# A change to a kernel

A Trainium2 kernel in raw Bass. Each change is traced through the code before it is run; then its result is given, and at the end why.

## The inputs

From the reference program:

~~~python
D_MODEL = 1024
BATCH = 1
SEQ = 256
DEPTH = 2
CHUNK = 64
Q_BLOCK = 128
ROPE_THETA = 500000.0
NORM_EPS = 1e-6
N_MIXERS = 2
DA_HEADS = 8
DA_HEAD_DIM = D_MODEL // (2 * DA_HEADS)
DA_ROT = DA_HEAD_DIM // 4
MLA_HEADS = 16
MLA_Q_RANK = 384
MLA_KV_RANK = 256
MLA_NOPE = 64
MLA_ROPE = 32
MLA_V = 64
FFN_HIDDEN = 2816
CONV_WIDTH = 3
N_DA_LAYERS = (DEPTH + N_MIXERS - 1) // N_MIXERS
N_MLA_LAYERS = DEPTH // N_MIXERS
N_CONV_LAYERS = (DEPTH + N_MIXERS - 1) // N_MIXERS
N_ATTN_LAYERS = DEPTH // N_MIXERS
N_HEADS = 16
N_KV_HEADS = 4
HEAD_DIM = D_MODEL // N_HEADS
GROUP = N_HEADS // N_KV_HEADS
WINDOW = 128
BLOCK = 128
NEG_INF = -1e30
N_BUCKETS = 32
MAX_DISTANCE = 128
PEER_HEADS = 8
N_KEYS = 128
N_EXPERTS = N_KEYS * N_KEYS
PEER_TOPK = 16
QUERY_DIM = 256
SUB_DIM = QUERY_DIM // 2
PEER_CHUNK = 128
RMS_EPS = 1e-6
_drawn_inputs = setup_inputs
def setup_inputs(seed=0):
    out = dict(first_inputs(seed))
    for name, value in second_inputs(seed + 1).items():
        if name != "x":
            out[name + "_2"] = value
    return out
def setup_inputs(seed=0):
    import zlib
    import numpy as np
    out = dict(_drawn_inputs(seed))
    spreads = {}
    factors = {'attn_norm_g': 2.85,
     'ffn_norm_g': 4.421,
     'da_subln_g': 4.836,
     'mla_q_norm_g': 8.0,
     'mla_kv_norm_g': 8.0,
     'ffn_conv_b': 4.578,
     'final_norm_g': 4.127,
     'attn_norm_g_2': 8.0,
     'attn_sink_2': 8.0,
     'rel_bias_2': 8.0,
     'ffn_norm_g_2': 8.0,
     'peer_w_q_2': 3.814,
     'peer_subkeys_2': 3.816,
     'peer_u_2': 4.225,
     'peer_v_2': 3.794,
     'final_norm_g_2': 2.879}
    for name, (base, spread) in spreads.items():
        noise = np.random.default_rng([zlib.crc32(name.encode()), seed]).standard_normal(out[name].shape)
        drawn = base * np.exp(spread * noise) if base else spread * noise
        out[name] = __import__('jax').numpy.asarray(drawn.astype(out[name].dtype))
    for name, factor in factors.items():
        out[name] = (out[name] * factor).astype(out[name].dtype)
    return out
~~~

## The kernel

This version passes the check below. Parts that the changes do not touch are left out, as marked.

~~~python
from contextlib import ExitStack
import numpy as np
import concourse.bass as bass
from concourse import mybir
ALU = mybir.AluOpType
ACT = mybir.ActivationFunctionType
AX = mybir.AxisListType
F32 = mybir.dt.float32
F32R = mybir.dt.float32r
U32 = mybir.dt.uint32
P = 128
T = 256
TT = T // P
D = 1024
KD = D // P
# ... lines 16 to 84 left out
IN_X = TT * D // T
def program(nc, I, consts, hot, laid_columns, laid_rows, out):
# ... lines 87 to 134 left out
    with ExitStack() as ctx:
# ... lines 136 to 147 left out
        X = sb("X", [P, TT, D])
# ... lines 149 to 172 left out
        aside = nc.dram_tensor("x_aside", [P, TT, D], F32, kind="Internal").ap()
        dtab = nc.dram_tensor("rel_bias_table", [GQA_H, 512], F32, kind="Internal").ap()
        def view(start, *dims):
            n = 1
            for d in dims:
                n *= d
            a = arena[:, start:start + n]
            if len(dims) == 1:
                return a
            names = "abcd"[:len(dims)]
            return a.rearrange("p (" + " ".join(names) + ") -> p " + " ".join(names),
                               **{k: d for k, d in zip(names[1:], dims[1:])})
# ... lines 185 to 200 left out
        def S(name):
            if name not in sems:
                sems[name] = ctx.enter_context(nc.semaphore(name))
            return sems[name]
# ... lines 205 to 211 left out
        XS = view(30720, TT, D)
# ... lines 213 to 217 left out
        fing = view(26000, D)
        lam_sum = small[:, 0:2]
        lamt = small[:, 240:248]
        neg_lam = small[:, 4:5]
        ss = small[:, 8:16]
        rstd = small[:, 16:24]
        sinks = small[:, 24:40]
        neg_sinks = small[:, 40:56]
        subg = small[:, 56:57]
        nmax = small[:, 64:96].rearrange("p (s t) -> p s t", t=TT)
        twice = small[:, 96:128].rearrange("p (s t) -> p s t", t=TT)
        den = small[:, 96:128]
        rden = small[:, 128:160].rearrange("p (s t) -> p s t", t=TT)
        sink_e = small[:, 160:192]
        sst = small[:, 192:208]
        rst = small[:, 208:224]
        rst_root = small[:, 64:80]
        minus1 = small[:, 6:7]
        class Att:
            pass
        da = Att()
        da.name, da.nsub, da.nheads, da.e = "da", 2 * DA_H, DA_H, 2 * DA_DH
        da.scale = DA_DH ** -0.5
        da.nqt, da.nkt, da.rows = DA_H, DA_H, P
        qkv = view(0, TT, 3 * D)
        da.qsrc = lambda t, j: qkv[:, t, j * P:(j + 1) * P]
        da.ksrc = lambda t, j: qkv[:, t, D + j * P:D + (j + 1) * P]
        vda = view(24576, TT, DA_H, 2 * DA_DH + 1)
        da.v = lambda t, h: vda[:, t, h, :]
        da.qT, da.kT = view(6144, DA_H, T), [view(8192, DA_H, T), view(10240, DA_H, T)]
# ... lines 248 to 255 stand in the diff
        mla.scale = MLA_DQK ** -0.5
        mla.nqt, mla.nkt, mla.rows = MLA_H, MLA_H, MLA_DQK
        proj = view(0, TT, MLA_IN)
        mq = view(1344, TT, MLA_H, MLA_DQK)
        mv = view(26944, TT, MLA_H, MLA_V + 1)
        mk = view(6464, TT, MLA_H, MLA_DQK)
        mla.qsrc = lambda t, j: mq[:, t, j, :]
        mla.ksrc = lambda t, j: mk[:, t, j, :]
        mla.v = lambda t, h: mv[:, t, h, :]
# ... lines 265 to 271 stand in the diff
        mla.ktmp = view(23872 + 1100, 2, TT, MLA_ROPE // 2)
        gqa = Att()
        gqa.name, gqa.nsub, gqa.nheads, gqa.e = "gqa", GQA_H, GQA_H, GQA_DH
        gqa.scale = GQA_DH ** -0.5
        gqa.nqt, gqa.nkt, gqa.rows = GQA_H // 2, GQA_KV, P
        gqkv = view(0, TT, (GQA_H + 2 * GQA_KV) * GQA_DH)
        kdup = view(3072, TT, GQA_KV, 2, GQA_DH)
        gqa.qsrc = lambda t, j: gqkv[:, t, j * P:(j + 1) * P]
# ... lines 280 to 286 stand in the diff
        gqa.place = lambda s: (s // 2, s // 4, s % 2)
        gbias = view(15360, 3, GQA_H, P)
        for a in (da, mla, gqa):
            a.ring = a.PT.shape[1]
            a.need = (lambda s: s) if a is mla else (lambda s: s // 2)
        for a in (da, mla):
            a.segs = [(0, 0, P), (1, P, T)]
            a.blocks = [(0, 0, 0), (1, 0, P), (1, 1, T)]
        gqa.segs = [(0, 0, T), (1, T, T)]
        gqa.blocks = [(0, 0, 0), (0, 1, P), (1, 0, T), (1, 1, T + P)]
        def new_pairs(a, s):
            last = a.need(min(s + 2, a.nsub - 1))
            return range(0 if s == 0 else a.need(min(s + 1, a.nsub - 1)) + 1, last + 1)
        def sums_at(t, s):
            q = t * 16 + s
            return q // 7, (q % 7) * 65
        def sums_in(b):
            n = min(7, 2 * 16 - 7 * b)
            return 7 * b, n, PS[:, b, 0:n * 65].rearrange("p (q e) -> p q e", e=65)
        rq = view(0, 16, T)
        rsc = view(4096, TT, 16, P)
        rsc2 = view(8192, TT, 16, P)
        skT = view(14336, 16, P)
        sv = view(16384, TT, 16, TOPK)
        si = view(16896, TT, 16, TOPK)
        sif = view(17408, TT, 16, TOPK)
        cand = view(17920, TT, PH, CAND)
        cand2 = view(22016, TT, PH, CAND)
        tv = view(26112, TT, PH, TOPK)
        tp = view(26368, TT, PH, TOPK)
        tpf = view(26624, TT, PH, TOPK)
# ... lines 318 to 350 left out
        def _(pe):
# ... lines 352 to 487 left out
            def attention(a, groups):
# ... lines 489 to 498 left out
                def pair(j):
                    free = [(aq, j + 1)] + ([(ak, len(a.kT) * (j + 1))] if j < a.nkt else [])
                    b = aux((nm, "qk", j), free, bank())
                    for t in range(TT):
                        i = pe.transpose(PS[0:a.rows, b, t * P:(t + 1) * P], a.qsrc(t, j), ident)
                        o = PS[0:a.rows, b, T + t * P:T + (t + 1) * P]
                        if j < a.nkt and a is gqa:
# ... lines 506 to 509 left out
                def scores(s):
                    qt, kt, c2 = a.place(s)
                    b = aux((nm, "s", s), [(am, 2 * s + 2)], bank())
                    pe.wait_ge(aq, qt + 1)
                    pe.wait_ge(ak, len(a.kT) * (kt + 1))
                    for t, c, n in a.segs:
                        i = pe.matmul(PS[:, b, c:c + n], a.qT[0:a.rows, qt, t * P:(t + 1) * P], a.kT[c2][0:a.rows, kt, 0:n],
                                      start=True, stop=True)
                    i.then_inc(aux_full, 1)
                def turn_weights(s):
                    pe.wait_ge(aw, s + 1)
                    b = aux((nm, "p", s), [(ap, s + 1)], bank())
                    for n, (_, _, c) in enumerate(a.blocks):
                        i = pe.transpose(PS[:, b, n * P:(n + 1) * P], a.S[:, s, c:c + P], ident)
                    i.then_inc(aux_full, 1)
                def values(s):
                    pe.wait_ge(ap, s + 1)
                    h = s // 2 if a is da else s
                    if a is da and s % 2 == 0 and h >= 2:
                        pe.wait_ge(S("da_o_read"), 2 * (h - 1))
                    for t in range(TT):
                        ks = [(n, kt) for n, (qt, kt, _) in enumerate(a.blocks) if qt == t]
                        b, c = (2 * (h % 2) + t, (s % 2) * (a.e + 1)) if a is da else sums_at(t, s)
                        for n, kt in ks:
                            i = pe.matmul(PS[:, b, c:c + a.e + 1], a.PT[:, s % a.ring, n * P:(n + 1) * P], a.v(kt, h),
                                          start=(kt == 0), stop=(n == ks[-1][0]))
                    i.then_inc(av, 1)
                if a is gqa:
                    b = aux((nm, "v"), [(S("v_turned"), 1)], bank())
                    for t in range(TT):
# ... lines 540 to 553 stand in the diff
                            pe.wait_ge(S("v_turned"), 1)
# ... lines 555 to 562 stand in the diff
            def peer(layer):
                B, G0 = plan[f"peer{layer}"]
                a0 = layer * P
                h_summed, a_made = S("h_summed"), S("a_made")
                h0 = (P - LEAD) * layer - LEAD
                def hidden(i, ex=0, exa=0):
                    n = u_block(layer, i)
                    pe.wait_ge(lo_made, made(n) + ex)
                    if i >= LEAD + 2:
                        pe.wait_ge(h_summed, h0 + i - 1 + exa)
                    elif layer:
                        pe.wait_ge(h_summed, P - LEAD)
                    s = n % RING
                    for k in range(KD):
                        if i == LEAD and k % 2 == 0:
                            pe.wait_ge(S("x_low"), 4 * layer + k // 2 + 1)
                        w = slice(k * P, (k + 1) * P)
                        both = PS[:, 6 + i % 2, :].rearrange("p (c t) -> p c t", c=2)
                        pe.matmul(both, hi[:, s, w], xx[:, :, k, :], start=k == 0, stop=False)
                        m = pe.matmul(both[:, 0, :], lo[:, s, w], xh[:, k, :], start=False, stop=k == KD - 1)
                    m.then_inc(split_used, 1)
                def values(i, ex=0, exa=0):
                    n = v_block(layer, i)
                    pe.wait_ge(lo_made, made(n) + ex)
                    pe.wait_ge(a_made, a0 + i + 1 + exa)
                    s = n % RING
                    for t in range(TT):
                        for h in range(2):
                            ts = slice(t * P, (t + 1) * P)
                            w = slice(h * 512, (h + 1) * 512)
                            m = mm3(PS[:, 2 * ((G0 + h) % 2) + t, :], Ah[:, i % 2, ts], Al[:, i % 2, ts],
                                    hi[:, s, w], lo[:, s, w], i == 0, i == P - 1)
                            if i == P - 1 and not (t and h):
                                m.then_inc(part_summed, 1)
                    m.then_inc(split_used, 1)
# ... lines 598 to 601 left out
                for i in range(4):
                    values(i)
                with pe.Fori(0, (LEAD - 6) // 4, 1) as it:
                    for i in range(4, 8):
                        values(i, it * 4, it * 4)
                values(LEAD - 2)
                for i in (LEAD, LEAD + 1):
                    hidden(i)
                    values(i - 1)
                with pe.Fori(0, (P - LEAD - 2) // 4, 1) as it:
                    for i in range(LEAD + 2, LEAD + 6):
                        hidden(i, it * 8, it * 4)
                        values(i - 1, it * 8, it * 4)
                values(P - 1)
# ... lines 616 to 713 left out
            turn("oda", lambda t, k: da.O[:, t, k * P:(k + 1) * P])
# ... lines 715 to 750 left out
            attention(mla, (G0, G0 + 1))
            acc_free[G0 - 2] = acc_free[G0 - 1] = [(S("mla_o_read"), 5)]
            pe.wait_ge(S("mla_o_made2"), 2)
            turn("omla", lambda t, k: mla.O[:, t, k * P:(k + 1) * P])
# ... lines 755 to 765 left out
            for layer in range(2):
                if layer:
# ... lines 768 to 771 left out
                    attention(gqa, (G0, G0 + 1))
                    acc_free[G0 - 2] = acc_free[G0 - 1] = [(S("gqa_o_read"), 5)]
                    pe.wait_ge(S("gqa_o_made2"), 2)
                    turn("ogqa", lambda t, k: gqa.O[:, t, k * P:(k + 1) * P])
# ... lines 776 to 781 left out
        def _(act):
# ... lines 783 to 794 left out
            def turned(name, gain, first=0):
                base, kcs = xt[name]
                for k in range(kcs):
# ... lines 798 to 802 left out
                    cp.activation(xh[:, first + k, :], PS[:, b, (k % 2) * T:(k % 2 + 1) * T], ACT.Copy,
                                  scale=sc).then_inc(xt_hi, 1)
            def norm(name, gain=None):
                i, adds, j = norms[name]
                def scale(t):
                    act.wait_ge(S("rstd_made"), 2 * i + t + 1)
                    cp.activation(XS[:, t, 512:D], X[:, t, 512:D], ACT.Copy, scale=rstd[:, t:t + 1]).then_inc(xs_made, 1)
                def root(t):
                    act.wait_ge(ms_made, 2 * i + t + 1)
                    cp.activation(ss[:, 6 + t:7 + t], ss[:, 4 + t:5 + t], ACT.Sqrt).then_inc(rt_made, 1)
                whole = name not in ("f0", "f1") + BEHIND
                if not adds:
                    act.wait_ge(S("set_up"), 1)
                cp.activation(small[:, 58:59], ss[:, 4:5], ACT.Sqrt)
                for q, (t, w) in enumerate(quarters):
                    if adds:
                        act.wait_ge(x_new, adds - 3 + q)
                    elif q % 2 == 0:
                        act.wait_ge(S(f"x_in{t}"), 16)
                    cp.activation(XS[:, t, w], X[:, t, w], ACT.Square, scale=D ** -0.5,
                                  accum_out=ss[:, q:q + 1]).then_inc(sq_made, 1)
                    if q == (2 if name in ("n6", "f1") else 1):
                        root(0)
                    if q == 2 and whole:
                        scale(0)
                if name in BEHIND:
                    turned(name, gain)
                    root(1)
                    return
                root(1)
                if whole:
                    scale(1)
                if gain is not None:
                    turned(name, gain)
            def rows_copy(name, g, G0, size, dst, bank_ex=0, ex=0):
                cp.copy(dst(0), PS[:, 2 * (G0 % 2), 0:size]).then_inc(S("copied_act"), 1)
            def attention(a):
                nm = a.name
# ... lines 841 to 850 stand in the diff
                        cp.activation(a.S[:, s, c:c + w], a.S[:, s, c:c + w], ACT.Tanh, scale=-1.0,
                                      bias=nmax[:, s, t:t + 1]).then_inc(S(f"{nm}_tanh_made"), 1)
                def probs(s):
                    act.wait_ge(aux_full, aux_at[(nm, "p", s)])
                    if s >= a.ring:
                        act.wait_ge(S(f"{nm}_values_made"), s - a.ring + 1)
                    cp.activation(a.PT[:, s % a.ring, 0:w_all], PS[:, aux_bank[(nm, "p", s)], 0:w_all], ACT.Square,
                                  scale=0.5, bias=minus1).then_inc(S(f"{nm}_pT_made"), 1)
                if a is gqa:
                    act.wait_ge(aux_full, aux_at[(nm, "v")])
# ... lines 861 to 867 stand in the diff
                            act.wait_ge(S(f"{nm}_kT_made"), len(a.kT) * (j + 1))
                        cp.activation(a.qT[0:a.rows, j, :], PS[0:a.rows, aux_bank[(nm, "qk", j)], 0:T], ACT.Copy,
# ... lines 870 to 884 stand in the diff
                        cp.activation(sink_e, sink_e, ACT.Tanh).then_inc(S("sink_tanh"), 1)
                    if a is gqa and s == a.nsub + 1:
                        act.wait_ge(S("sink_recip"), 1)
                        cp.activation(sink_e, sink_e, ACT.Square, scale=2.0, bias=minus1).then_inc(S("sink_exp"), 1)
                splits_to(plan[f"{nm}_wo"][0] + AHEAD)
                if a is da:
                    act.wait_ge(S("da_ms_made"), 1)
                    cp.activation(rst_root, sst, ACT.Sqrt).then_inc(S("da_rt_made"), 1)
            def after(B):
                act.wait_ge(split_used, B)
            def load(dst, src):
                act.dma_start(dst, src).then_inc(params_in, 16)
            load(con[:, P:], consts[:, P:])
            load(lamv, laid_rows[:, 0:4 * DA_DH].rearrange("o (k d) -> o k d", d=DA_DH).to_broadcast([P, 4, DA_DH]))
            load(sinks, laid_rows[:, 4 * DA_DH:].to_broadcast([P, GQA_H]))
            load(subg, I["da_subln_g"].rearrange("l (p o) -> p (l o)", o=1))
            load(hotv[0:BUCKETS + 1, :], hot[:, 0:512])
            load(relv[0:BUCKETS, :], I["rel_bias_2"])
            load(relv[BUCKETS:BUCKETS + 1, :], hot[BUCKETS:BUCKETS + 1, 512:])
            act.wait_ge(S("columns_in"), 16)
            norm("n0", G_ATTN)
            splits_to(1)
            act.wait_ge(S("rstd_made"), 1)
            B, G0 = plan["da_qkv"]
            def qkv_copy(g, it=0):
                ex = it * 2
                act.wait_ge(split_used, B + 4 * g + 4 + ex * 4)
                src = PS[:, 2 * ((G0 + g) % 2), :]
                if g >= 4:
                    cp.activation(vda[:, 0, 4 * g - 16:4 * g - 12, 0:2 * DA_DH],
                                  src.rearrange("p (h e) -> p h e", e=2 * DA_DH), ACT.Copy,
                                  scale=rstd[:, 0:1]).then_inc(S("copied_act"), 1)
                else:
                    cp.activation(qkv[:, 0, bass.ds(g * 512 + ex * 512, 512)], src, ACT.Copy,
                                  scale=rstd[:, 0:1]).then_inc(S("copied_act"), 1)
# ... lines 920 to 936 left out
            def ffn(layer, nm, gain):
# ... lines 938 to 941 left out
                def conv_a(g, it=0):
                    act.wait_ge(split_used, B + 4 * g + 4 + it * 8)
                    for n in range(4):
                        col = (2 * g + n if n < 2 else FT + 2 * g + n - 2) + it * 4
                        cp.activation(cbuf[:, g % 2, n, :], PS[:, 2 * ((G0 + g) % 2) + n // 2, (n % 2) * T:(n % 2 + 1) * T],
                                      ACT.Identity, scale=pT[:, bass.ds(W + 4 * FT + col, 1)],
                                      bias=pT[:, bass.ds(W + 6 * FT + col, 1)]).then_inc(S("conv_a"), 1)
                def silu(g, it=0):
                    act.wait_ge(S("conv_made"), 4 * (base + g) + 4 + it * 8)
                    cp.activation(sil[:, g % 2, :], cbuf[:, g % 2, 0:2, :].rearrange("p a b -> p (a b)"),
                                  ACT.Tanh, scale=0.5).then_inc(S("silu_made"), 1)
# ... lines 953 to 976 left out
            def rows_linear(name, groups, dst, after=(), normed=None):
# ... lines 978 to 984 left out
                def copy(g):
# ... lines 986 to 990 left out
                    else:
                        act.wait_ge(S("rstd_made"), 2 * norms[normed][0] + 1)
                        cp.activation(o, ps, ACT.Copy, scale=rstd[:, 0:1]).then_inc(S("copied_act"), 1)
# ... lines 994 to 1001 left out
            def squares(x, c0, c1):
                act.wait_ge(S("copied_dve"), copies + x + 1)
                act.wait_ge(S("copied_act"), copies + x + 1)
                for t in range(TT):
                    cp.activation(XS[:, t, c0:c1], proj[:, t, c0:c1], ACT.Square,
# ... lines 1007 to 1030 left out
            attention(mla)
# ... lines 1032 to 1038 left out
            for g in range(6):
# ... lines 1040 to 1045 left out
                elif g < 4:
                    act.wait_ge(S("mix_u"), g - 1)
                    for k in range(4 * (g - 2), 4 * (g - 1)):
                        cp.activation(cvZ[:, k, :], cvU[:, k, :], ACT.Copy,
                                      scale=pT[:, W_CONV2 + KD + k:W_CONV2 + KD + k + 1]).then_inc(S("mix_z"), 1)
# ... lines 1051 to 1055 left out
            def routing(layer):
# ... lines 1057 to 1082 left out
                cp.activation(tv, tv, ACT.Tanh, scale=0.25).then_inc(S("weights_tanh"), 1)
# ... lines 1084 to 1086 left out
                cp.activation(tv, tv, ACT.Square, scale=2.0, bias=minus1).then_inc(S("weights_exp"), 1)
# ... lines 1088 to 1145 left out
            attention(gqa)
# ... lines 1147 to 1153 left out
            for n, (t, w) in enumerate(((0, slice(0, D)),) + tuple(quarters[2:])):
# ... lines 1155 to 1158 left out
        def _(dve):
# ... lines 1160 to 1176 left out
            def rsqrt(ms, root, out, tmp):
# ... lines 1178 to 1180 left out
                return V.scalar_tensor_tensor(out, tmp, 1.5, out, ALU.add, ALU.mult)
            def exp_small(x, n, ni, r, p):
                link(V.tensor_scalar(x, x, -87.0, 88.0, ALU.max, ALU.min))
                link(V.tensor_scalar(n, x, 1.0 / float(np.log(2.0)), 12582912.0, ALU.mult, ALU.add))
                link(V.tensor_scalar(n, n, 12582912.0, None, ALU.subtract))
                link(V.scalar_tensor_tensor(r, n, -0.693359375, x, ALU.mult, ALU.add))
                link(V.scalar_tensor_tensor(r, n, 2.12194440054690583e-4, r, ALU.mult, ALU.add))
# ... lines 1188 to 1191 left out
                for k in range(7, 0, -1):
                    link(V.scalar_tensor_tensor(p, p, terms[k], r, ALU.add, ALU.mult))
                link(V.tensor_scalar(p, p, 1.0, None, ALU.add))
                link(V.tensor_scalar(n, n, 127.0, None, ALU.add))
# ... lines 1196 to 1216 left out
            def mean(name, t):
                i, adds, j = norms[name]
                dve.wait_ge(sq_made, 4 * i + 2 * t + 2)
                V.tensor_scalar(ss[:, 4 + t:5 + t], ss[:, 2 * t:2 * t + 1], ss[:, 2 * t + 1:2 * t + 2], EPS, ALU.add,
                                ALU.add).then_inc(ms_made, 1)
# ... lines 1222 to 1225 left out
            def scaled(name, t):
                i, adds, j = norms[name]
                dve.wait_ge(S("rstd_made"), 2 * i + t + 1)
                if name in ("f0", "f1"):
                    dve.wait_ge(S("gain_in"), 16 if name == "f0" else 32)
                    to, made = (X, x_new) if name == "f0" else (XS, S("final_made"))
                    for w in ((slice(0, 512), slice(512, D)) if t else (slice(0, D),)):
# ... lines 1233 to 1243 left out
            def add_x(name, B_end, then, gain):
# ... lines 1245 to 1247 left out
                for q, (t, w) in enumerate(quarters):
# ... lines 1249 to 1255 left out
                    V.tensor_tensor(X[:, t, w], X[:, t, w], PS[:, 2 * ((G0 + q % 2) % 2) + t, :], ALU.add).then_inc(x_new, 1)
# ... lines 1257 to 1268 left out
                scaled(then, 1)
                if gain is not None:
                    turned(then, gain)
            def wide(name, n, then, gain):
                splits_to(plan[name][0] + n + 2)
                add_x(name, plan[name][0] + n, then, gain)
            def rope(x1, x2, cos, sin, t1, t2, o1=None, o2=None):
                last([V.tensor_tensor(t1, x1, sin, ALU.mult), V.tensor_tensor(t2, x2, sin, ALU.mult)])
                o1, o2 = (x1 if o1 is None else o1), (x2 if o2 is None else o2)
                last([V.tensor_tensor(o1, x1, cos, ALU.mult), V.tensor_tensor(o2, x2, cos, ALU.mult)])
                last([V.tensor_tensor(o1, o1, t2, ALU.subtract), V.tensor_tensor(o2, o2, t1, ALU.add)])
            def clear_keys(a):
                v = vda if a is da else vback
                last([V.memset(a.kT[0][P // 2:P, :, :], 0.0), V.memset(a.kT[1][0:P // 2, :, :], 0.0),
                      V.memset(v[:, :, :, a.e:a.e + 1], 1.0)])
            def attention(a):
                nm = a.name
                cols = a.segs[-1][1] + a.segs[-1][2]
                def largest(s):
                    dve.wait_ge(aux_full, aux_at[(nm, "s", s)])
                    b = aux_bank[(nm, "s", s)]
                    if a is gqa and s % 4 == 0:
                        dve.wait_ge(S(f"bias_in{s // 4}"), 48)
                    for t, c, w in a.segs:
                        extra = gbias[:, 1 - t:3 - t, s, :] if a is gqa else mask[:, 2 * P - w:2 * P].unsqueeze(1)
                        k = w // P if a is gqa else 1
                        V.tensor_tensor_reduce(a.S[:, s, c:c + w].rearrange("p (k n) -> p k n", k=k),
                                               PS[:, b, c:c + w].rearrange("p (k n) -> p k n", k=k), extra, -1.0,
                                               neg_sinks[:, s:s + 1] if a is gqa else 3.0e38, ALU.add, ALU.min,
                                               nmax[:, s, t:t + 1]).then_inc(S(f"{nm}_max_made"), 1)
                def begin(s):
# ... lines 1300 to 1310 stand in the diff
                    o = PS[:, b:b + 2, 0:2 * (a.e + 1)].rearrange("p t (c e) -> p t c e", c=2)
                    link(V.reciprocal(rden[:, 2 * h:2 * h + 2, :].rearrange("p c t -> p t c"), o[:, :, :, a.e]))
                    link(V.tensor_scalar(rden[:, 2 * h + 1, :], rden[:, 2 * h + 1, :], neg_lam, None, ALU.mult))
                    last([V.tensor_scalar(da.otmp[:, t, :], o[:, t, 0, 0:a.e], rden[:, 2 * h, t:t + 1], None, ALU.mult) for t in range(TT)])
# ... lines 1315 to 1321 stand in the diff
                            n = a.rows // len(a.kT)
# ... lines 1323 to 1336 stand in the diff
                                    ALU.add).then_inc(S("sink_diff"), 1)
                    dve.wait_ge(S("sink_tanh"), 1)
                    link(V.tensor_scalar(sink_e, sink_e, -1.0, 1.0, ALU.mult, ALU.add))
                    V.reciprocal(sink_e, sink_e).then_inc(S("sink_recip"), 1)
                oview = a.O.rearrange("p t (h e) -> p t h e", e=a.e)
                if a is da:
                    dve.wait_ge(S("da_sq_made"), 2 * DA_H)
                    V.tensor_scalar(sst, sst, 1.0 / (2 * DA_DH), EPS, ALU.mult, ALU.add).then_inc(S("da_ms_made"), 1)
                    dve.wait_ge(S("da_rt_made"), 1)
                    link(rsqrt(sst, rst_root, rst, small[:, 240:256]))
                    for t in range(TT):
                        r = rst[:, t * DA_H:(t + 1) * DA_H].unsqueeze(2).to_broadcast([P, DA_H, a.e])
                        V.tensor_tensor(oview[:, t], oview[:, t], r, ALU.mult).then_inc(S("da_o_made2"), 1)
                    splits_to(plan["da_wo"][0] + 1)
                    return
                dve.wait_ge(S(f"{nm}_values_made"), a.nsub)
                parts = [sums_in(b) for b in range(5)]
                inv = rden.rearrange("p s t -> p (s t)")
                if a is gqa:
                    dve.wait_ge(S("sink_exp"), 1)
                    last([V.tensor_tensor(den[:, q:q + n], o[:, :, a.e], sink_e[:, q:q + n], ALU.add) for q, n, o in parts])
                    link(V.reciprocal(inv, den))
                else:
                    last([V.reciprocal(inv[:, q:q + n], o[:, :, a.e]) for q, n, o in parts])
                for q, n, o in parts:
                    cuts = [q] + [x for x in (16,) if q < x < q + n] + [q + n]
                    for x0, x1 in zip(cuts, cuts[1:]):
                        i = V.tensor_tensor(oview[:, x0 // 16, x0 % 16:x0 % 16 + x1 - x0, :], o[:, x0 - q:x1 - q, 0:a.e],
                                            inv[:, x0:x1].unsqueeze(2).to_broadcast([P, x1 - x0, a.e]), ALU.mult)
                    i.then_inc(S(f"{nm}_o_read"), 1)
# ... lines 1367 to 1393 left out
            link(V.tensor_reduce(lam_sum, lamp, AX.X, ALU.add))
# ... lines 1395 to 1399 left out
            link(V.tensor_scalar(neg_lam, neg_lam, -LAMBDA_INIT, None, ALU.add))
            splits_to(4)
            heads = qkv[:, :, 0:2 * D].rearrange("p t (x g d) -> p t x g d", x=2, d=DA_DH)
# ... lines 1403 to 1427 left out
            def ffn(layer):
# ... lines 1429 to 1431 left out
                def conv(g, back, it=0):
                    tap = 2 - back
                    dve.wait_ge(S("conv_a") if back == 1 else S("conv_b"), 4 * (base + g) + 4 + it * 8)
                    for n in range(4):
# ... lines 1436 to 1438 left out
                        i = V.scalar_tensor_tensor(c, u, pT[:, bass.ds(W + tap * 2 * FT + col, 1)], c, ALU.mult, ALU.add)
                        i.then_inc(S("conv_b") if back == 1 else S("conv_made"), 1)
                def prod_out(g, it=0):
# ... lines 1442 to 1444 left out
                    V.scalar_tensor_tensor(sil[:, g % 2, :], sil[:, g % 2, :], 1.0, gate, ALU.add, ALU.mult).then_inc(S("gate_made"), 1)
# ... lines 1446 to 1496 left out
            def scaled_part(x, c0, c1):
                m = slice(2 * x, 2 * x + 2)
                dve.wait_ge(S("mla_sq"), 2 * x + 2)
                V.tensor_scalar(sst[:, m], sst[:, m], 1.0 / (c1 - c0), EPS, ALU.mult, ALU.add).then_inc(S("mla_ms"), 1)
# ... lines 1501 to 1518 left out
            for t in range(TT):
                cos = con[:, C_MCOS + t * R:C_MCOS + (t + 1) * R]
                sin = con[:, C_MSIN + t * R:C_MSIN + (t + 1) * R]
                rope(proj[:, t, c0:c0 + R], proj[:, t, c0 + R:c0 + 2 * R], cos, sin, mla.ktmp[:, 0, t], mla.ktmp[:, 1, t],
                     mla.kpe[:, t, 0:R], mla.kpe[:, t, R:2 * R])
            for t in range(TT):
                link(V.tensor_copy(mk[:, t, :, MLA_NOPE:MLA_DQK], mla.kpe[:, t, :].unsqueeze(1).to_broadcast([P, MLA_H, MLA_ROPE])))
# ... lines 1526 to 1531 left out
            def rope_q(t):
# ... lines 1533 to 1536 left out
                rope(mq[:, t, :, MLA_NOPE:MLA_NOPE + R], mq[:, t, :, MLA_NOPE + R:MLA_DQK], cos, sin,
                     mla.tmp[:, 0, t], mla.tmp[:, 1, t])
# ... lines 1539 to 1552 left out
            attention(mla)
# ... lines 1554 to 1559 left out
            for g in range(6):
# ... lines 1561 to 1565 left out
                if g in (2, 3):
# ... lines 1567 to 1574 left out
                    last([V.scalar_tensor_tensor(cvZ[:, k, 1:T], cvU[:, k, 0:T - 1], pT[:, W_CONV2 + k:W_CONV2 + k + 1],
                                                 cvZ[:, k, 1:T], ALU.mult, ALU.add) for k in ks])
                    last([V.scalar_tensor_tensor(cvZ[:, k, 0:T - 1], cvU[:, k, 1:T], pT[:, W_CONV2 + 2 * KD + k:W_CONV2 + 2 * KD + k + 1],
                                                 cvZ[:, k, 0:T - 1], ALU.mult, ALU.add) for k in ks])
# ... lines 1579 to 1587 left out
            def routing(layer):
# ... lines 1589 to 1617 left out
                for t in range(TT):
                    halves = sv[:, t].rearrange("p (h c) k -> p h c k", c=2)
                    n = WHOLE * TOPK
                    for lo_a, hi_a, nb, c0 in ((0, WHOLE, TOPK, 0), (WHOLE, TOPK, CUT, n)):
                        na = hi_a - lo_a
                        dst = cand[:, t, :, c0:c0 + na * nb].rearrange("p h (a b) -> p h a b", a=na)
                        ins = V.tensor_tensor(dst, halves[:, :, 0, lo_a:hi_a].unsqueeze(3).to_broadcast([P, PH, na, nb]),
                                              halves[:, :, 1, 0:nb].unsqueeze(2).to_broadcast([P, PH, na, nb]), ALU.add)
# ... lines 1626 to 1636 left out
                for r, step_p, first in ((ra, TOPK, 0), (rb, CUT, WHOLE * TOPK - WHOLE * CUT)):
                    link(V.tensor_scalar(r, tpf, 1.0 / step_p, -first / step_p - (step_p - 1) / (2.0 * step_p), ALU.mult, ALU.add))
                    link(V.tensor_scalar(r, r, whole, None, ALU.add))
                    link(V.tensor_scalar(r, r, whole, None, ALU.subtract))
                link(V.tensor_tensor(ra, ra, rb, ALU.max))
                link(V.tensor_scalar(rows_end[:, 0], ra, float(CUT), float(WHOLE * TOPK - WHOLE * CUT), ALU.mult, ALU.add))
# ... lines 1643 to 1646 left out
                for c in range(2):
# ... lines 1648 to 1654 left out
                    V.tensor_reduce(sel[:, c].rearrange("p t k -> p (t k)"), seltmp[c].rearrange("p g k m -> p (g k) m"),
                                    AX.X, ALU.add).then_inc(S("sel_made"), 1)
                    dve.wait_ge(S("sel_made"), 3 * layer + c + 1)
                dve.wait_ge(S("weights_tanh"), layer + 1)
                link(V.tensor_scalar(tv, tv, -1.0, 1.0, ALU.mult, ALU.add))
# ... lines 1660 to 1662 left out
                last([V.tensor_reduce(wsum, tv, AX.X, ALU.add)])
# ... lines 1664 to 1691 left out
            def peer(layer):
# ... lines 1693 to 1715 left out
                def add_parts(i, ex=0):
                    dve.wait_ge(split_used, u_block(layer, i) + 1 + 2 * ex)
                    dve.wait_ge(S("a_made"), P * layer + i - 1 + ex)
                    V.tensor_reduce(gl[:, i % 2, :], PS[:, 6 + i % 2, :].rearrange("p (c t) -> p t c", c=2), AX.X,
                                    ALU.add).then_inc(S("h_summed"), 1)
# ... lines 1721 to 1725 left out
                        add_parts(LEAD + x, it * 2)
                        split(M + p0 + 2 * x, BLK, it * 4)
                        split(M + p0 + 2 * x + 1, BLK, it * 4)
                add_parts(P - 2)
                split(B + 2 * P - 1)
                add_parts(P - 1)
                nxt[0] = B + 2 * P
                if layer == 0:
                    splits_to(B + 2 * P + 2)
                add_x(f"peer{layer}", B + 2 * P, *(("f1", None) if layer else ("n6", G_ATTN2)))
            routing(0)
            peer(0)
            clear_keys(gqa)
            rows_linear("gqa_qkv", [([2] * 4, 512, 0)] * 3, lambda t, g: gqkv[:, t, g * 512:(g + 1) * 512], (), "n6")
            dve.wait_ge(S("copied_act"), tcopies["gqa_qkv"] + 3)
            dve.wait_ge(S("copied_dve"), tcopies["gqa_qkv"] + 3)
            last([V.tensor_copy(kdup[:, t], gqkv[:, t, D:D + GQA_KV * GQA_DH].rearrange("p (g d) -> p g d", d=GQA_DH)
                                .unsqueeze(2).to_broadcast([P, GQA_KV, 2, GQA_DH])) for t in range(TT)])
            V.tensor_copy(small[:, 5:6], neg_lam).then_inc(S("gqa_rows_ready"), 1)
            attention(gqa)
            turned("ogqa", None)
            wide("gqa_wo", 8, "n7", G_FFN2 + KD)
            routing(1)
            peer(1)
        @block.gpsimd
        def _(pool):
            def attention(a):
                cols = a.segs[-1][1] + a.segs[-1][2]
                def double(s):
                    pool.wait_ge(S(f"{a.name}_max_made"), 2 * s + 2)
# ... lines 1756 to 1762 stand in the diff
                    if s + 1 < a.nsub:
                        double(s + 1)
                    plus_one(s)
            attention(da)
            attention(mla)
            for layer in range(2):
                if layer:
                    attention(gqa)
                a0 = layer * P
                pool.wait_ge(split_used, plan[f"wq{layer}"][0] + 16)
                for n in range(4):
                    w = slice(2 * n, 2 * n + 2)
                    nc.gpsimd.tensor_tensor(xw[:, w, :], xl[:, w, :].bitcast(F32), xh[:, w, :].bitcast(F32),
                                            ALU.add).then_inc(S("x_whole"), 1)
                pool.wait_ge(S("places_made"), layer + 1)
                st = seltmp[1]
                for m in range(DVE_KEYS, TOPK):
                    nc.gpsimd.tensor_scalar(st[:, :, :, m], tijf[:, 1].rearrange("p t h k -> p (t h) k"), float(m), None,
                                            ALU.is_equal).then_inc(S("keys_compared"), 1)
                pool.wait_ge(S("keys_compared"), (TOPK - DVE_KEYS) * (layer + 1))
                keys = sif.rearrange("p t (h c) k -> p (t h) c k", c=2)[:, :, 1, DVE_KEYS:]
                nc.gpsimd.tensor_tensor(st[:, :, :, DVE_KEYS:], st[:, :, :, DVE_KEYS:],
                                        keys.unsqueeze(2).to_broadcast([P, TT * PH, TOPK, TOPK - DVE_KEYS]),
                                        ALU.mult).then_inc(S("keys_picked"), 1)
                def lead_low(i, ex=0):
                    pool.wait_ge(S("lead_high"), LEAD * layer + i + 1 + ex)
                    if i >= 2:
                        pool.wait_ge(split_used, v_block(layer, i - 2) + 1 + ex)
                    g = G[:, bass.ds(i + ex, 1), :].rearrange("p a b -> p (a b)")
                    nc.gpsimd.tensor_tensor(Al[:, i % 2, :], g, Ah[:, i % 2, :].bitcast(F32), ALU.subtract).then_inc(S("a_made"), 1)
# ... lines 1793 to 1812 left out
        def _(sp):
# ... lines 1814 to 1855 left out
            def even(name, w, groups, cols=None):
                B = plan[name][0]
                w = tiles(w)
                for g in range(groups):
                    c = 512 * (g if cols is None else cols[g])
# ... lines 1861 to 1883 left out
            sp.dma_start(fing, I["final_norm_g"].unsqueeze(0).to_broadcast([P, D])).then_inc(S("gain_in"), 16)
# ... lines 1885 to 1923 left out
            sp.dma_start(fing, I["final_norm_g_2"].unsqueeze(0).to_broadcast([P, D])).then_inc(S("gain_in"), 16)
# ... lines 1925 to 1933 left out
def kernel(**inputs):
# ... lines 1935 to 1937 left out
    arrays, I = {}, {}
    for name in _INS:
# ... lines 1940 to 1942 left out
        if name == "peer_u_2":
            a = a.reshape(2, P, P, KD, P).transpose(0, 1, 4, 3, 2).reshape(2, P * P, D)
# ... lines 1945 to 1948 left out
        I[name] = nc.dram_tensor("in_" + name, a.shape, mybir.dt.from_np(a.dtype), kind="ExternalInput").ap()
# ... lines 1950 to 1961 left out
    out = nc.dram_tensor("out", (1, T, D), F32, kind="ExternalOutput").ap()
# ... lines 1963 to 1965 left out
~~~

## The check

Each version is built for the chip and then run in the instruction-level simulator with its race detector on. The run must end, and the outputs must be finite and agree with the reference within bounds. A version can fail by a data race, a semaphore race, a deadlock, NaN or inf, wrong values, a read of memory that it has not written, or a refusal by the build. The simulator fills memory that was never written with NaN and refuses most reads of bytes that still belong to an earlier tile. The race detector takes semaphore waits and drains, with what follows from them, as order. Queue order serves between TensorE's matmuls and transposes, except in the row-tile case below; on another engine it does not order a compute instruction's write after an earlier compute instruction's read, whatever the distance. It also counts as data races, when nothing orders them, two engines on one PSUM bank and 32-partition quadrant, reads included; two matmuls from different row tiles of one tiling mode into one bank and quadrant; and two Pool instructions in which different Q7 cores both read or both write the same 16 partitions, the cores being counted from each operand's start partition. A wait on an engine's compute instruction covers its earlier compute instructions. Most reads of SBUF or PSUM bytes last written under another tensor's name are refused, padding included.

## Change 1, to the kernel above

~~~diff
--- before.py
+++ after.py
@@ -248,8 +248,8 @@
         da.S, da.PT = view(12288, 16, 384), view(18432, 4, 384)
         da.O = qkv[:, :, 0:D]
         da.place = lambda s: (s // 2, s // 2, s % 2)
-        da.sq = view(19968, TT, D)
-        da.hb, da.otmp = view(22528, 4, 384), view(24064, TT, P)
+        da.sq = view(19968, TT, D // 2)
+        da.hb, da.otmp = view(21504, 5, 384), view(24064, TT, P)
         da.tmp = view(21504, 2, TT, 32, DA_ROT // 2)
         mla = Att()
         mla.name, mla.nsub, mla.nheads, mla.e = "mla", MLA_H, MLA_H, MLA_V
@@ -265,7 +265,7 @@
         mla.qT, mla.kT = view(9536, MLA_H, T), [view(13632, MLA_H, T)]
         mla.S, mla.PT = view(17728, 16, 384), view(23872, 8, 384)
         mla.O = view(1344, TT, D)
-        mla.hb = view(30016, 4, 384)
+        mla.hb = view(30016, 5, 384)
         mla.place = lambda s: (s, s, 0)
         mla.tmp = view(23872, 2, TT, MLA_H, MLA_ROPE // 2)
         mla.kpe = view(23872 + 1024, TT, MLA_ROPE)
@@ -280,7 +280,7 @@
         gqa.ksrc = lambda t, j: kdup[:, t, j, :, :].rearrange("p c d -> p (c d)")
         vback = view(27648, TT, GQA_KV, GQA_DH + 1)
         gqa.v = lambda t, h: vback[:, t, h // 4, :]
-        gqa.hb = view(25600, 4, 512)
+        gqa.hb = view(29200, 5, 512)
         gqa.qT, gqa.kT = view(4096, 8, T), [view(6144, 4, T), view(28176, 4, T)]
         gqa.S, gqa.PT = view(7168, 16, 512), view(23552, 4, 512)
         gqa.O = gqkv[:, :, 0:D]
@@ -540,14 +540,14 @@
                         i = pe.matmul(PS[:, b, t * T:(t + 1) * T], anti,
                                       gqkv[:, t, (GQA_H + GQA_KV) * GQA_DH:(GQA_H + 2 * GQA_KV) * GQA_DH], start=True, stop=True)
                     i.then_inc(aux_full, 1)
-                for s in range(a.nsub + 6):
+                for s in range(a.nsub + 7):
                     for j in new_pairs(a, s) if s < a.nsub else ():
                         pair(j)
                     if s < a.nsub:
                         scores(s)
-                    if 0 <= s - 4 < a.nsub:
-                        turn_weights(s - 4)
-                    if s == 6:
+                    if 0 <= s - 5 < a.nsub:
+                        turn_weights(s - 5)
+                    if s == 7:
                         for g in groups:
                             acc_ready(g)
                         if a is gqa:
@@ -555,8 +555,8 @@
                         if a is da:
                             pe.wait_ge(S("copied_act"), 6)
                             pe.wait_ge(S("copied_dve"), 6)
-                    if s >= 6:
-                        values(s - 6)
+                    if s >= 7:
+                        values(s - 7)
                 ao = S(f"{nm}_o_read")
                 acc_free[groups[-1]] = acc_free[groups[-1] - 1] = [(ao, 2 * DA_H if a is da else 5)]
                 bank_free[4] = [(ao, 2 * DA_H if a is da else 5)]
@@ -841,10 +841,10 @@
                 w_all = P * len(a.blocks)
                 def soft(s):
                     act.wait_ge(S(f"{nm}_twice_made"), s + 1)
-                    if s >= 4:
-                        act.wait_ge(S(f"{nm}_w_made"), s - 3)
+                    if s >= 5:
+                        act.wait_ge(S(f"{nm}_w_made"), s - 4)
                     for t, c, w in a.segs:
-                        cp.activation(a.hb[:, s % 4, c:c + w], a.S[:, s, c:c + w], ACT.Exp, scale=-2.0,
+                        cp.activation(a.hb[:, s % 5, c:c + w], a.S[:, s, c:c + w], ACT.Exp, scale=-2.0,
                                       bias=twice[:, s, t:t + 1]).then_inc(S(f"{nm}_guess_made"), 1)
                     act.wait_ge(S(f"{nm}_guess_made"), 2 * s + 2)
                     for t, c, w in a.segs:
@@ -861,7 +861,7 @@
                     cp.copy(vback[:, :, :, 0:GQA_DH],
                             PS[:, aux_bank[(nm, "v")], :].rearrange("p (t g d) -> p t g d", t=TT, d=GQA_DH)).then_inc(S("v_turned"), 1)
                 cp.activation(small[:, 58:59], ss[:, 4:5], ACT.Exp, scale=0.0)
-                for s in range(a.nsub + (9 if a is da else 5)):
+                for s in range(a.nsub + (11 if a is da else 6)):
                     for j in new_pairs(a, s) if s < a.nsub else ():
                         act.wait_ge(aux_full, aux_at[(nm, "qk", j)])
                         if j < a.nkt:
@@ -870,15 +870,15 @@
                                       scale=a.scale / 4).then_inc(S(f"{nm}_qT_made"), 1)
                     if s < a.nsub:
                         soft(s)
-                    if 0 <= s - 4 < a.nsub:
-                        probs(s - 4)
-                    if a is da and s == a.nsub + 4:
+                    if 0 <= s - 5 < a.nsub:
+                        probs(s - 5)
+                    if a is da and s == a.nsub + 5:
                         cp.activation(small[:, 58:59], ss[:, 4:5], ACT.Sqrt)
-                    if a is da and s % 2 == 1 and 0 <= s - 9 < a.nsub:
-                        h = (s - 9) // 2
+                    if a is da and s % 2 == 0 and 0 <= s - 10 < a.nsub:
+                        h = (s - 10) // 2
                         act.wait_ge(S("da_o_read"), 2 * h + 2)
                         for t in range(TT):
-                            cp.activation(da.sq[:, t, h * a.e:(h + 1) * a.e], da.O[:, t, h * a.e:(h + 1) * a.e], ACT.Square,
+                            cp.activation(da.sq[:, t, h % 4 * a.e:(h % 4 + 1) * a.e], da.O[:, t, h * a.e:(h + 1) * a.e], ACT.Square,
                                           accum_out=sst[:, t * DA_H + h:t * DA_H + h + 1]).then_inc(S("da_sq_made"), 1)
                     if a is gqa and s == a.nsub:
                         act.wait_ge(S("sink_diff"), 1)
@@ -1300,11 +1300,11 @@
                     dve.wait_ge(S(f"{nm}_tanh_made"), 2 * s + 2)
                     dve.wait_ge(S(f"{nm}_comp_made"), s + 1)
                     e = a.S[:, s, 0:cols]
-                    V.scalar_tensor_tensor(e, e, -1.0, a.hb[:, s % 4, 0:cols], ALU.add, ALU.mult).then_inc(S(f"{nm}_newton"), 1)
+                    V.scalar_tensor_tensor(e, e, -1.0, a.hb[:, s % 5, 0:cols], ALU.add, ALU.mult).then_inc(S(f"{nm}_newton"), 1)
                 def finish(s):
                     dve.wait_ge(S(f"{nm}_newton"), s + 1)
                     e = a.S[:, s, 0:cols]
-                    V.scalar_tensor_tensor(e, e, 4.0, a.hb[:, s % 4, 0:cols], ALU.add, ALU.mult).then_inc(S(f"{nm}_w_made"), 1)
+                    V.scalar_tensor_tensor(e, e, 4.0, a.hb[:, s % 5, 0:cols], ALU.add, ALU.mult).then_inc(S(f"{nm}_w_made"), 1)
                 def head_out(h):
                     dve.wait_ge(S("da_values_made"), 2 * h + 2)
                     b = 2 * (h % 2)
@@ -1315,7 +1315,7 @@
                     for t in range(TT):
                         V.scalar_tensor_tensor(da.O[:, t, h * a.e:(h + 1) * a.e], o[:, t, 1, 0:a.e], rden[:, 2 * h + 1, t:t + 1],
                                                da.otmp[:, t, :], ALU.mult, ALU.add).then_inc(S("da_o_read"), 1)
-                for s in range(a.nsub + (7 if a is da else 3)):
+                for s in range(a.nsub + (8 if a is da else 4)):
                     for j in new_pairs(a, s) if s < a.nsub else ():
                         if j < a.nkt:
                             dve.wait_ge(aux_full, aux_at[(nm, "qk", j)])
@@ -1323,14 +1323,14 @@
                             for c in range(len(a.kT)):
                                 V.tensor_copy(a.kT[c][c * n:(c + 1) * n, j, :],
                                               PS[c * n:(c + 1) * n, aux_bank[(nm, "qk", j)], T:2 * T]).then_inc(S(f"{nm}_kT_made"), 1)
-                    if 0 <= s - 3 < a.nsub:
-                        begin(s - 3)
+                    if 0 <= s - 4 < a.nsub:
+                        begin(s - 4)
                     if s < a.nsub:
                         largest(s)
-                    if 0 <= s - 3 < a.nsub:
-                        finish(s - 3)
-                    if a is da and s % 2 == 0 and s >= 8:
-                        head_out((s - 8) // 2)
+                    if 0 <= s - 4 < a.nsub:
+                        finish(s - 4)
+                    if a is da and s % 2 == 1 and s >= 9:
+                        head_out((s - 9) // 2)
                 if a is gqa:
                     dve.wait_ge(S("gqa_max_made"), 2 * GQA_H)
                     V.tensor_tensor(sink_e.rearrange("p (t s) -> p s t", t=TT), nmax, sinks.unsqueeze(2).to_broadcast([P, GQA_H, TT]),
@@ -1756,7 +1756,7 @@
                     nc.gpsimd.tensor_scalar(twice[:, s, :], nmax[:, s, :], 2.0, None, ALU.mult).then_inc(S(f"{a.name}_twice_made"), 1)
                 def plus_one(s):
                     pool.wait_ge(S(f"{a.name}_guess_made"), 2 * s + 2)
-                    h = a.hb[:, s % 4, 0:cols]
+                    h = a.hb[:, s % 5, 0:cols]
                     nc.gpsimd.tensor_scalar(h, h, 1.0, None, ALU.add).then_inc(S(f"{a.name}_comp_made"), 1)
                 double(0)
                 for s in range(a.nsub):
~~~

### Trace

1. Hunks in order.
- da views: `da.sq` halves to [P,2,512]; `da.hb` becomes 5 slots at 21504.
- mla: `mla.hb` gets 5 slots at 30016.
- gqa: `gqa.hb` moves from 25600 to 29200 and gets 5 slots of 512.
- PE: loop `nsub + 7`, `turn_weights(s - 5)`, accumulator waits at `s == 7`, `values(s - 7)`.
- ACT soft: slot `s % 5`, wait `w_made` at s-4.
- ACT loop: +11/+6 trips, `probs(s - 5)`, squares on even s with h=(s-10)//2 into column `h % 4`.
- DVE: `s % 5` in newton and finish; loop +8/+4; lag 4; `head_out` on odd s.
- Pool: `plus_one` uses `s % 5`.

2. da layout in columns. S is 12288..18432, PT ends at 19968, new sq is 19968..20992, new hb is 21504..23424, `otmp` is 24064..24320, and vda starts at 24576. The new hb does overlap `da.tmp`, which is 21504 + 2·2·32·8 = 21504..22528. Can ACT write hb while rope still reads tmp? The printed `rope` helper runs on DVE, ahead of `attention(da)`. The first Exp waits `twice_made` ≥ 1; Pool's `double(0)` waits `max_made` ≥ 2, raised by DVE's `largest(0)`, later in that queue. A wait on an engine's compute instruction covers its earlier compute instructions, so the rope accesses are ordered first. The whole of the new hb lies in bytes that old sq, tmp or old hb already used.

3. mla layout. hb is 30016..31936, and XS is 30720..32768. Slot 4 (31552..31936) now reaches XS row 0 columns 832..1023 and row 1 columns 0..191. Printed XS users before it are the norm, whose XS accesses come before `proj` exists, and `squares`, an ACT write. Slot 4 is first written in soft(4), behind `max_made` of score 4, hence behind PE scores made from `proj`. Later XS writes by a norm wait on `x_new`, downstream of the finished attention output. This closes.

4. gqa layout. Five slots at the old base would end at 28160 and hit vback (27648..28168), which explains the move. New hb is 29200..31760; `kT[1]` is 28176..29200, so they abut without overlap. PT ends at 25600. Slots 2 to 4 overlap XS from 30720. XS belongs to norm n6 before and n7 after. For n6, `gqa_qkv` is finished before scores(0), and every hb write is behind scores. For n7, the squares wait on `x_new`, which follows the output projection and therefore finish(15). Could Pool still be reading peer bytes in 29200..30720? Soft(0) waits a Pool increment, `twice_made`, issued after Pool's `lead_low` instructions. Other views in lines 205 to 217 and 318 to 350 are left out; none printed is live there during gqa.

5. Ring of hb. Soft(5) writes slot 0 and waits `w_made` ≥ 1, raised by finish(0), the slot's last reader. Finish(0) waits newton(0), which waits `comp_made` ≥ 1, so Pool is done too. Soft(15) waits `w_made` ≥ 11, finish(10), again slot 0. The count s-4 matches finish(s-5). All four users say `s % 5`.

6. Does the longer lag make a cycle? DVE trip 4: begin(0) needs tanh and comp of 0, both from ACT and Pool trip 0; Pool's `double(1)` ahead of plus_one(0) needs largest(1), DVE trip 1. ACT trip 5: soft(5) needs scores(5), largest(5), and finish(0), DVE trip 4. PE trip 5: turn_weights(0) needs `w_made` ≥ 1, DVE trip 4. ACT probs(0) needs that PE trip 5. PE trip 7: values(0) needs `pT_made` ≥ 1, ACT trip 5.
Middle, ring 4: probs(5) at ACT trip 10 needs values(1), PE trip 8. Every edge traced here but Pool's wait for largest(s+1) goes to an earlier trip or an earlier stage in the same trip, and that one goes to DVE trip s+1, ahead of begin(s) at DVE trip s+4. An aux bank held by p(s-5) is released by `probs` in ACT trip s. The rotation in `bank()` is left out, but each release condition printed has this shape.

7. Ends of the loops. PE trips 0..22: turn_weights(15) at 20, values(15) at 22. ACT non-da trips 0..21: probs(15) at 20. DVE non-da trips 0..19: finish(15) at 19. da DVE trips 0..23: head_out(0) at 9, head_out(7) at 23. da ACT trips 0..26: squares of head 0 at 10, head 7 at 24; trip 26 fails `s - 10 < 16`. Sixteen `da_sq_made` increments still meet DVE's wait of 2·8. No item is dropped.

8. gqa's sink: ACT at trip 16 waits `sink_diff` with probs(12..15) outstanding. DVE reaches it after finish(15), which needs soft(15) at ACT trip 15 and Pool, not probs. DVE's `values_made` wait comes after `sink_recip`, which only needs ACT's tanh. No cycle.

9. da banks. head_out(h) at trip 2h+9 waits `values_made` ≥ 2h+2, from PE trip 2h+8. Values(2h) at PE trip 2h+7 waits `da_o_read` ≥ 2(h-1), from head_out(h-2) at DVE trip 2h+5. PE and DVE therefore remain apart on banks 2(h%2). The acc_ready and `copied` waits at 7 precede values(0) in that trip.

10. sq aliasing: head h+4 overwrites head h's columns. Nothing printed reads them; the result goes to `accum_out`, whose column still uses h. Is write after write ordered without queue order? Head 0 (trip 10) and head 4 (trip 18) have soft(11)'s wait on ACT's own `guess_made` between them; head 2 at 14 has soft(15). Head 3 at trip 16 and head 7 at 24 have no soft between. But head 7 waits `da_o_read` ≥ 16, from head_out(7), behind values(15), behind probs(15) at ACT trip 20, after head 3's square. That chain closes it.

11. Weighing. Arithmetic and operand kinds are unchanged; only lags and places move. The riskiest new access is `gqa.hb` at 29200 over XS and possible unseen views; its printed conflicts close through `twice_made` and `x_new`. The sq alias closes through `da_o_read`. The forecast is that the version passes, with residual doubt from the views left out.

Verdict before the run: it passes the check (chance of passing: 85 in 100).

### Result

The version passed the check. It also gave the right result on a Trainium2 chip.

## Why change 1 passed

A near version failed with a data race:

~~~text
RaceCondition: Single-core race (core 0)
WRITE(arena_49) without proper synchronization with prior op WRITE(arena_49) which is Pool instruction #37, but this WRITE is only synchronized with Pool instructions through #35.
Prior Instruction I-14558 :  PL TensorScalarPtr wait:S[da_guess_made]>=32 out=[dt.float32@arena_49_set+21504:[[32768, 128], [1, 384]]] in=[dt.float32@arena_49_set+21504:[[32768, 128], [1, 384]], 1] op0=AluOpType.add reverse0=False op1=AluOpType.bypass reverse1=False apply_transpose=False is_tensor_scalar_addr=False is_scalar_tensor_tensor=False is_tensor_tensor_scan=False negate_second_output=False  update:S[da_comp_made]++1
[cut]
~~~

From that version to this one:

~~~diff
--- before.py
+++ after.py
@@ -249,5 +249,5 @@
         da.O = qkv[:, :, 0:D]
         da.place = lambda s: (s // 2, s // 2, s % 2)
-        da.sq = view(19968, TT, D)
+        da.sq = view(19968, TT, D // 2)
         da.hb, da.otmp = view(21504, 5, 384), view(24064, TT, P)
         da.tmp = view(21504, 2, TT, 32, DA_ROT // 2)
@@ -879,5 +879,5 @@
                         act.wait_ge(S("da_o_read"), 2 * h + 2)
                         for t in range(TT):
-                            cp.activation(da.sq[:, t, h * a.e:(h + 1) * a.e], da.O[:, t, h * a.e:(h + 1) * a.e], ACT.Square,
+                            cp.activation(da.sq[:, t, h % 4 * a.e:(h % 4 + 1) * a.e], da.O[:, t, h * a.e:(h + 1) * a.e], ACT.Square,
                                           accum_out=sst[:, t * DA_H + h:t * DA_H + h + 1]).then_inc(S("da_sq_made"), 1)
                     if a is gqa and s == a.nsub:
~~~

The place that could most easily have broken is `da.sq` against the moved `da.hb`. `da.hb` now starts at 21504. `view(19968, TT, D // 2)` ends `da.sq` at 20992, so they share no byte.

With `view(19968, TT, D)`, as in the near version, `da.sq` runs to 22016. Its t=1 row starts at 20992, so head 4's square there begins at 21504, inside slot 0. The message's prior write is `plus_one(15)`: `S[da_guess_made]>=32` is 2·15+2, and 15 % 5 = 0 puts it at 21504.

The message does not name the later write; likely it is ACT's head 4 square, at trip 18. That square waits for head_out(4), DVE trip 17, where DVE has only passed begin(13). ACT's own soft(15) waits for `double(15)`, which Pool issues two instructions before `plus_one(15)`: #35 against #37, as the message counts. begin(15), which waits for `plus_one(15)`, comes at DVE trip 19.

The rule comes from the check: a compute instruction's write needs a chain of waits or drains from another engine's earlier access to the same bytes. The passing kernel before the change had `da.hb` at 22528, clear of 22016.

Folding by `h % 4` makes heads share columns; soft's waits on `guess_made`, and `da_o_read` for head 7, order those writes.

The trace in hindsight. Steps 2 and 10 decided it: step 2 set down "new sq is 19968..20992, new hb is 21504..23424", and step 10 ordered the writes of heads that share columns. The gap is one of weight: no step said that the halving is what frees 21504..22016 for the ring, or tested head 4's square against `plus_one(15)`, and step 11 ranked `gqa.hb` as the riskiest access instead. Step 4's views in left-out lines and step 6's `bank()` rotation rested on code not printed; the simulator pass settles both for the check, and the chip run gave the right result.

To carry over. When a ring of buffers is moved or grown inside a shared arena and stages are lagged further, add up the end of each neighbouring scratch view, and where bytes meet, trace a chain of waits or drains from the ring's last writer and last readers to the scratch write.
